# A change to a kernel

A Trainium2 kernel in raw Bass. Each change is traced through the code before it is run; then its result is given, and at the end why.

## The inputs

From the reference program:

~~~python
D_MODEL = 1024
BATCH = 1
SEQ = 256
DEPTH = 2
N_A_LAYERS = DEPTH // 2
N_B_LAYERS = DEPTH - N_A_LAYERS
D_FF = 2816
A_HEADS = 8
A_KEY_DIM = 128
A_VAL_DIM = D_MODEL // A_HEADS
A_FORGET_DIM = A_HEADS * A_KEY_DIM
A_VAL_WIDTH = A_HEADS * A_VAL_DIM
A_IN_WIDTH = 2 * A_FORGET_DIM + 2 * A_VAL_WIDTH
A_CHUNK = 64
B_WINDOWS = (128, 512, 2048)
B_DILATIONS = (1, 4, 16)
B_GROUPS = 3
B_HEADS = 16
B_HEAD_DIM = D_MODEL // B_HEADS
B_QKV_WIDTH = B_GROUPS * B_HEADS * B_HEAD_DIM
B_BLOCK = 128
NUM_BUCKETS = 32
MAX_DISTANCE = 2048
EPS = 1e-6
N_A_LAYERS_2 = DEPTH // 2
N_B_LAYERS_2 = DEPTH - N_A_LAYERS_2
HEAD_DIM = 64
SB_HEADS = D_MODEL // HEAD_DIM
SWA_Q_HEADS = D_MODEL // HEAD_DIM
SWA_KV_HEADS = 4
SWA_GROUP = SWA_Q_HEADS // SWA_KV_HEADS
WINDOW = 128
Q_BLOCK = 128
ROPE_THETA = 10000.0
RMS_EPS = 1e-6
FFN_RES_SCALE = 0.5
_drawn_inputs = setup_inputs
def setup_inputs(seed=0):
    out = dict(first_inputs(seed))
    for name, value in second_inputs(seed + 1).items():
        if name != "x":
            out[name + "_2"] = value
    return out
def setup_inputs(seed=0):
    import zlib
    import numpy as np
    out = dict(_drawn_inputs(seed))
    spreads = {}
    factors = {'k_gain': 3.381,
     'b_q_gain': 3.607,
     'ffn1_norm_2': 6.31,
     'mix_norm_2': 4.928,
     'ffn2_norm_2': 7.312,
     'kv_norm_2': 8.0,
     'swa_sinks_2': 166.074,
     'final_norm_2': 23.987}
    for name, (base, spread) in spreads.items():
        noise = np.random.default_rng([zlib.crc32(name.encode()), seed]).standard_normal(out[name].shape)
        drawn = base * np.exp(spread * noise) if base else spread * noise
        out[name] = __import__('jax').numpy.asarray(drawn.astype(out[name].dtype))
    for name, factor in factors.items():
        out[name] = (out[name] * factor).astype(out[name].dtype)
    return out
~~~

## The kernel

This version passes the check below. Parts that the changes do not touch are left out, as marked.

~~~python
import math
from contextlib import ExitStack
import numpy as np
import concourse.bass as bass
from concourse import mybir
ALU = mybir.AluOpType
ACT = mybir.ActivationFunctionType
AX = mybir.AxisListType
F32 = mybir.dt.float32
F32R = mybir.dt.float32r
I32 = mybir.dt.int32
P = 128
T = 256
D = 1024
KC = D // P
FF = 2816
FC = FF // P
FPAIRS = FC // 2
W2 = 2 * P
NPAIR = KC // 2
# ... lines 21 to 27 left out
GROUPS = 3
# ... lines 29 to 33 left out
SWAPPED = 1
A_HEADS = 8
LEVELS = 8
HALF_BLOCK = P // 2
# ... lines 38 to 40 left out
HALVES = {
    "k8": ((0, 4 * W2, 4), (4 * W2, 4 * W2, 4)),
    "k11": ((0, 6 * W2, 6), (6 * W2, 5 * W2, 5)),
}
SLOT = FC // 2 * W2
HALF = 6 * W2
# ... lines 47 to 54 left out
CONST_AT = {}
# ... lines 56 to 60 left out
def constants():
    c = np.zeros((P, CONST_COLS), np.float32)
    def put(name, value):
        at, width = CONST_AT[name]
        c[:value.shape[0], at:at + width] = value.reshape(value.shape[0], width)
# ... lines 66 to 78 left out
    for half in range(2):
# ... lines 80 to 89 left out
    half = HD // 2
# ... lines 91 to 103 left out
def build_program(nc, io, upto=None):
# ... lines 105 to 107 left out
    def sem(name):
        return ctx.enter_context(nc.semaphore(name))
# ... lines 110 to 113 left out
    fills = [NPAIR]
# ... lines 115 to 119 left out
    for layer in layers:
        if layer.startswith("ffn"):
            stage(f"up{layer[3:]}", "k8", 2 * FPAIRS)
            stage(f"down{layer[3:]}", "k11", 2 * NPAIR, 2)
        if layer == "hgrn":
            stage("hgrn", "k8", 4 * A_HEADS // 2)
        if layer == "dil":
            stage("dil", "k8", 3 * GROUPS * HEADS // 4)
        if layer == "stick":
            stage("stick", "k8", 3 * HEADS // 4)
        if layer == "swa_kv":
            stage("swa_kv", "k8", 2)
        if layer == "swa":
            stage("swa", "k8", HEADS // 4)
        if layer in ("hgrn", "dil", "stick", "swa"):
            stage(f"{layer}_out", "k8", NPAIR)
# ... lines 136 to 160 left out
    update_of = {name: e for e, (name, _) in enumerate(updates)}
    LAST = len(updates) - 1
    g_before, k_before = [], []
    for e in range(LAST + 1):
        g_before.append(KC * sum(u[0] == "g" for _, us in updates[:e] for u in us))
        k_before.append(KC * sum(u[0] == "k" for _, us in updates[:e] for u in us))
# ... lines 167 to 169 left out
    raw = sb("raw", [P, 4, HALF])
# ... lines 171 to 194 left out
    CONSTS = CONST_AT["hg_mask"][0]
    cst = sb("cst", [P, CONSTS])
# ... lines 197 to 199 left out
    q_gain = sb("q_gain", [P, GROUPS])
    lb = sb("lb", [P, A_HEADS])
    oml = sb("oml", [P, A_HEADS])
    ln_oml = sb("ln_oml", [P, A_HEADS])
    lbt = sb("lbt", [P, 4, A_HEADS])
    eps = sb("eps", [P, 1])
    sinks = sb("sinks", [P, HEADS])
    r = sb("r", [P, 2, T])
    ms = sb("ms", [P, T])
    ms_ln = sb("ms_ln", [P, T])
    r0 = sb("r0", [P, T])
    r_col = sb("r_col", [P, P])
    r_diag = sb("r_diag", [P, P])
    newton = sb("newton", [P, 2, T])
    sq = sb("sq", [P, 2 * T])
    acc = sb("acc", [P, 2 * T])
    sq_two = sb("sq_two", [P, 2 * T])
    sq_last = newton.rearrange("p c t -> p (c t)")
    squares_of = (acc, sq, sq_two, sq_last)
    def const(name):
        at, width = CONST_AT[name]
        return cst[:, at:at + width]
    flat = lambda t: t.rearrange("p c t -> p (c t)")
    ident, ones = const("ident"), const("ones")
    region = ExitStack()
    hT = sb("hT", [P, FC, 2, T], F32R, region)
    gate = sb("gate", [P, 2 * T], F32, region)
    gate_e = sb("gate_e", [P, 2 * T], F32, region)
    gate_s = sb("gate_s", [P, 2 * T], F32, region)
    gate_r = sb("gate_r", [P, 2 * T], F32, region)
    h = sb("h", [P, 2 * T], F32, region)
    kv_t = sb("kv_t", [P, 2 * T], F32, region)
    kv_c = sb("kv_c", [P, 2 * T], F32, region)
    kv_s = sb("kv_s", [P, 2 * T], F32, region)
    kdup = sb("kdup", [P, KV_HEADS, T], F32, region)
    v2 = sb("v2", [P, 2, KV_HEADS * HD], F32, region)
    rope = sb("rope", [P, 2, T], F32, region)
    swa_mask = sb("swa_mask", [P, T], F32, region)
    region.close()
    init = ExitStack()
    x_in = sb("x_in", [P, T // P, D], F32, init)
    rows_in = sb("rows_in", [P, P], F32, init)
    out_sb = sb("out_sb", [P, T // P, D], F32, init)
    init.close()
    bias_dram = nc.dram_tensor("bias_by_distance", (GROUPS * HEADS * P * ROW,), F32, kind="Internal").ap()
    ps = ctx.enter_context(nc.psum_tensor("ps", [P, 8, 2 * T], F32))
    UP_BANKS, DOWN_BANKS = (3, 0), (3, 5)
    X_BANKS = (0, 1, 5, 6)
    OUT_TURNED = (0, 1, 2, 7)
    BANK_LAST = 3
    BANK_SUM = 2
    OUT_BANKS = {"hgrn_out": (0, 1, 6, 7), "dil_out": (0, 1, 2, 6), "stick_out": (0, 1, 2, 5), "swa_out": (0, 1, 2, 6)}
    def out_before(name):
        return (NPAIR - 1) * [n for n in OUT_BANKS if n in stages].index(name)
    w_arrived = [sem(f"w_arrived{q}") for q in range(4)]
    hi_done = sem("hi_done")
    lo_done = sem("lo_done")
    slot_done = sem("slot_done")
    first_half_done = sem("first_half_done")
    evac_done = sem("evac_done")
# ... lines 260 to 266 stand in the diff
    aux_ready = sem("aux_ready")
    lb_steps = sem("lb_steps")
    lb_exp = sem("lb_exp")
    lb_ready = sem("lb_ready")
    eps_ready = sem("eps_ready")
    bias_in, bias_masked, bias_made, bias_copied, bias_stored = [sem(n) for n in ("bias_in", "bias_masked", "bias_made", "bias_copied", "bias_stored")]
    xhi_done = sem("xhi_done")
    xg_ready = sem("xg_ready")
    xk_ready = sem("xk_ready")
    sq_done = sem("sq_done")
    acc_done = sem("acc_done")
    ss_ready = sem("ss_ready")
    ms_ready = sem("ms_ready")
    ms_ln_done = sem("ms_ln_done")
    r0_ready = sem("r0_ready")
    newton_a = sem("newton_a")
    newton_b = sem("newton_b")
    r_ready = sem("r_ready")
    r_col_ready = sem("r_col_ready")
    gate_copied = sem("gate_copied")
    h_copied, h_made = sem("h_copied"), sem("h_made")
    gate_made = sem("gate_made")
    half_added = sem("half_added")
    gate_exp = sem("gate_exp")
    gate_den = sem("gate_den")
    gate_ln = sem("gate_ln")
    sig_ready = sem("sig_ready")
    gr_done = sem("gr_done")
    gs_done = sem("gs_done")
    hhi_done = sem("hhi_done")
    hT_ready = sem("hT_ready")
    out_ready = sem("out_ready")
    o_ready = sem("o_ready")
    final_y = sem("final_y")
    final_turned = sem("final_turned")
    final_copied = [sem(f"final_copied{t}") for t in range(T // P)]
    out_stored = sem("out_stored")
    def at(st, i, j):
        return st["base"] + j + 2 * i, st["base"] // 2 + i, j
    def ahead_of(st, i, j):
        n, n2, par = at(st, i, j)
        if isinstance(i, int):
            return n + 2, n2 + 1, par, kinds[n + 2] if n + 2 < len(kinds) else None
        return n + 2, n2 + 1, par, st["kind"]
    def first_to_last(eng, count, body):
        body(0)
        with eng.Fori(1, count - 1) as i:
            body(i)
        body(count - 1)
    def bank_of(fill):
        return ps[:, fill % 2, :]
    def pair(ap):
        return ap.rearrange("p (c t) -> p c t", c=2)
    def r_of(e):
        return r[:, e % 2:e % 2 + 1, :].broadcast_to([P, 2, T])
    def hidden(i, part):
        return hT[:, bass.ds(2 * i, 2), part, :]
    def wide(bank, part):
        return ps[:, bank:bank + 2, T * part:T * (part + 1)]
    x_flat = flat(x[:, :, :])
    xpair = lambda m: x_flat[:, 2 * T * m:2 * T * (m + 1)]
    operand = {"g": (xg_hi, xg_lo), "k": (xk_hi, xk_lo)}
    ffn_weights = [(io["ffn_w_in"][layer, k], io["ffn_w_out"][layer, k]) for layer in range(2) for k in range(2)]
    ffn_weights += [(io[f"ffn{k}_w_in_2"][layer], io[f"ffn{k}_w_out_2"][layer]) for layer in range(2) for k in (1, 2)]
    order = [name for name in stages if name in reads]
    before = dict(zip(order[1:], order))
# ... lines 333 to 368 left out
    HG_TICKS = HG_SLOTS + NPAIR
# ... lines 370 to 397 left out
    def hg_cols(hd):
        return slice(T * (hd % 2), T * (hd % 2 + 1))
# ... lines 400 to 427 left out
        sem(n) for n in ("dl_scored", "dl_biased", "dl_neg", "dl_exp", "dl_rd", "dl_sc0", "dl_sc1")]
# ... lines 429 to 432 left out
    DL_TICKS = DL_SLOTS + NPAIR
# ... lines 434 to 449 left out
    def dl_qk_number(t):
        u, j, _ = dl_slot(t)
# ... lines 452 to 461 left out
    def dl_rows(a, g):
        odd = (a + (g == SWAPPED)) % 2
        return slice(HD * odd, HD * (odd + 1))
# ... lines 465 to 476 left out
    sk_hi = sb("sk_hi", [P, 6 * T], F32R, region)
    sk_lo = sb("sk_lo", [P, 6 * T], F32R, region)
    region.close()
    sk_const = sem("sk_const")
    sk_hid, sk_lod = sem("sk_hid"), sem("sk_lod")
    sk_z, sk_abs, sk_ex, sk_ln, sk_spd, sk_sum, sk_wr = [sem(n) for n in ("sk_z", "sk_abs", "sk_ex", "sk_ln", "sk_spd", "sk_sum", "sk_wr")]
    sk_pv, sk_ohi = [sem(n) for n in ("sk_pv", "sk_ohi")]
    SK_UNITS = HEADS // 4
    SK_QK = 2 * SK_UNITS
    SK_SLOTS = SK_QK + SK_UNITS
    SK_TICKS = SK_SLOTS + NPAIR
    SK_BANK, SK_OUT = 2, 6
    sk_all = ps[:, SK_BANK:SK_BANK + 4, :].rearrange("p b n -> p (b n)")[:, T:7 * T]
    def sk_first(ap, odd):
        return ap[:, T + 2 * T * odd:3 * T + 2 * T * odd].rearrange("p (a t) -> p a t", a=2)
    def sk_second(ap, odd):
        return ap[:, 5 * T * odd:5 * T * odd + T].rearrange("p (a t) -> p a t", a=2)
    def sk_scores_at(t):
        return [u for u in range(SK_UNITS) if t == 2 * u + 2]
    def sk_sums_at(t):
        return [u for u in range(SK_UNITS) if t == 2 * u + 4]
    def sk_values_at(t):
        return [u for u in range(SK_UNITS) if t == SK_QK + u + 1]
    kv_rope_in = sem("kv_rope_in")
    kv_rot, kv_cos, kv_sin, kv_sum, kv_dup, kv_dupd = [
        sem(n) for n in ("kv_rot", "kv_cos", "kv_sin", "kv_sum", "kv_dup", "kv_dupd")]
    KV_ROT, KV_DUP = 6, 5
    def rope_of(which):
        return rope[:, which:which + 1, :].broadcast_to([P, 2, T])
    region = ExitStack()
    sw_t = sb("sw_t", [P, 2, 2 * T], F32, region)
    sw_c = sb("sw_c", [P, 2, 2 * T], F32, region)
    sw_q = sb("sw_q", [P, 2, 2 * T], F32, region)
    sw_s = sb("sw_s", [P, 2 * T], F32, region)
    sw_S = sb("sw_S", [P, 2, 6 * T], F32, region)
    sw_PT = sb("sw_PT", [P, 6 * T], F32, region)
    sw_max, sw_nmax, sw_sum, sw_sink, sw_den, sw_rcp = [
        sb(n, [P, 2, 2, 4], F32, region) for n in ("sw_max", "sw_nmax", "sw_sum", "sw_sink", "sw_den", "sw_rcp")]
    sw_oT = [sb(f"sw_oT{n}", [P, KC, T], F32R, region) for n in range(2)]
    region.close()
    sw_rot, sw_cos, sw_sin, sw_qr, sw_scored, sw_masked, sw_neg, sw_dm, sw_exp, sw_snk = [
        sem(n) for n in ("sw_rot", "sw_cos", "sw_sin", "sw_qr", "sw_scored", "sw_masked", "sw_neg", "sw_dm", "sw_exp", "sw_snk")]
    sw_dn, sw_rd, sw_sc0, sw_sc1, sw_turned, sw_PTd, sw_pv, sw_ohi, sw_even = [
        sem(n) for n in ("sw_dn", "sw_rd", "sw_sc0", "sw_sc1", "sw_turned", "sw_PTd", "sw_pv", "sw_ohi", "sw_even")]
    SW_UNITS = HEADS // 4
    SW_TICKS = SW_UNITS + NPAIR
    SW_BANK, SW_OUT = 3, 7
    def sw_scores(a, tile):
        c, odd = divmod(a, 2)
        return ps[:, SW_BANK + odd, T * c:T * (c + 1)] if tile else ps[:, SW_BANK + 2, P * a:P * (a + 1)]
    def sw_biased(u, a, tile):
        S = sw_S[:, u % 2, :]
        return S[:, T * a:T * (a + 1)] if tile else S[:, 4 * T + P * a:4 * T + P * (a + 1)]
    sw_turn = ps[:, SW_BANK:SW_BANK + 3, :].rearrange("p b n -> p (b n)")
    def sw_keys0(ap, a):
        return ap[:, T * a:T * (a + 1)]
    def sw_keys1(ap, a):
        return ap[:, 4 * T + P * a:4 * T + P * (a + 1)]
    def sw_at(t, offset):
        return [u for u in range(SW_UNITS) if u + offset == t]
# ... lines 537 to 543 stand in the diff
                sp.wait_ge(lo_done, 2 * n + half + 1)
                sp.dma_start(raw[:, 2 * par + half, :size].rearrange("p (k w) -> p k w", w=W2),
                             source(k, k + chunks)).then_inc(w_arrived[2 * par + half], 16)
                k += chunks
        def columns(w):
            v = w.rearrange("(k p) n -> p k n", p=P)
            return lambda col, k0=0: lambda a, b: v[:, k0 + a:k0 + b, bass.ds(col, W2)]
# ... lines 551 to 557 stand in the diff
            with sp.Fori(0, NPAIR) as i:
                load(*at(st, i, 0), "k11", w_out(i * W2))
                load(*at(st, i, 1), "k11", w_out(i * W2, FC // 2))
        def twos(name, col, skip=0, count=None):
            st = {**stages[name], "base": stages[name]["base"] + 2 * skip}
            w, first = col
            take = columns(w)
            with sp.Fori(0, (count or st["count"]) // 2) as i:
                for j in range(2):
                    load(*at(st, i, j), "k8", take(2 * W2 * i + (first + W2 * j)))
        def rows_of(name, w):
            st = stages[name]
            with sp.Fori(0, NPAIR // 2) as i:
                for j in range(2):
                    n, _, par = at(st, i, j)
                    for half in range(2):
                        sp.wait_ge(lo_done, 2 * n + half + 1)
                        sp.dma_start(raw[:, 2 * par + half, :D], w[bass.ds(4 * P * i + P * (2 * j + half), P), :]).then_inc(w_arrived[2 * par + half], 16)
        def two_units(name, sources):
            st = stages[name]
            per = len(sources)
            with sp.Fori(0, HEADS // 8) as v:
                for j, (w, first) in enumerate(2 * sources):
                    load(*at(st, per * v + j // 2, j % 2), "k8", columns(w)(2 * W2 * v + (first + W2 * (j // per))))
        def units(name, sources):
            st = stages[name]
            per = len(sources)
            with sp.Fori(0, HEADS // 4) as u:
                for j, (w, first) in enumerate(sources):
                    load(*at(st, per // 2 * u + j // 2, j % 2), "k8", columns(w)(W2 * u + first))
        for layer in layers:
            if layer.startswith("ffn"):
                ffn(int(layer[3:]))
            if layer == "hgrn":
                two_units("hgrn", [(io["a_w_in"][0], D * part) for part in range(3)])
                twos("hgrn", (io["a_w_in"][0], 3 * D), 3 * A_HEADS // 4, D // W2)
                rows_of("hgrn_out", io["a_w_out"][0])
            if layer == "dil":
                two_units("dil", [(w, D * g) for g in range(GROUPS) for w in (io["b_w_q"][0], io["w_kv"])]
                          + [(io["w_kv"], QKV + D * g) for g in range(GROUPS)])
                rows_of("dil_out", io["b_w_o"][0])
            if layer == "stick":
                units("stick", [(io["sb_w_qkv_2"][0], 0), (io["sb_w_qkv_2"][0], D)])
                twos("stick", (io["sb_w_qkv_2"][0], 2 * D), HEADS // 4, D // W2)
                rows_of("stick_out", io["sb_w_o_2"][0])
            if layer == "swa_kv":
                twos("swa_kv", (io["kv_w_2"], 0))
            if layer == "swa":
                twos("swa", (io["swa_w_q_2"][0], 0))
                rows_of("swa_out", io["swa_w_o_2"][0])
        for t in range(T // P):
            sp.wait_ge(final_copied[t], t + 1)
            sp.dma_start(io["out"][0, P * t:P * (t + 1), :], out_sb[:, t, :]).then_inc(out_stored, 16)
        sp.wait_ge(out_stored, 16 * (T // P))
    @block.tensor
    def _(pe):
        pe.sem_inc(slot_done, 2)
        pe.sem_inc(first_half_done, 2)
        def products(n, n2, par, kind, hi, lo, fill, bank, wait_x=None, mid=None):
            pe.wait_ge(evac_done, fill + 1)
            k = 0
            total = sum(chunks for _, _, chunks in HALVES[kind])
            for half, (_, _, chunks) in enumerate(HALVES[kind]):
                pe.wait_ge(lo_done, 2 * n + half + 5)
                for k in range(k, k + chunks):
                    if wait_x:
                        pe.wait_ge(wait_x[0], wait_x[1] + k + 1)
                    for m in range(2):
                        out = ps[:, bank, T * m:T * (m + 1)]
                        w = slice(W2 * k + P * m, W2 * k + P * (m + 1))
# ... lines 628 to 636 left out
        def value_products(n, n2, par, kind, hi, lo, fill, bank, mid=None):
            pe.wait_ge(evac_done, fill + 1)
            k = 0
            total = sum(chunks for _, _, chunks in HALVES[kind])
            for half, (_, _, chunks) in enumerate(HALVES[kind]):
                pe.wait_ge(lo_done, 2 * n + half + 5)
                for k in range(k, k + chunks):
                    for tt in range(T // P):
                        out, tok = ps[:, bank, W2 * tt:W2 * (tt + 1)], slice(P * tt, P * (tt + 1))
                        w = slice(W2 * k, W2 * (k + 1))
# ... lines 647 to 655 left out
        def wide_products(n, n2, par, kind, moving, fill, bank, waits, first=True, last=True, chunk0=0, mid=None):
# ... lines 657 to 659 left out
            total = sum(chunks for _, _, chunks in HALVES[kind])
            for half, (_, _, chunks) in enumerate(HALVES[kind]):
                pe.wait_ge(lo_done, 2 * n + half + 5)
                for k in range(k, k + chunks):
# ... lines 664 to 666 left out
                    for m in range(2):
                        out = ps[:, bank + m, :]
                        w = slice(W2 * k + P * m, W2 * k + P * (m + 1))
# ... lines 670 to 677 left out
        def sum_squares(e):
            pe.wait_ge(acc_done, NPAIR * (e + 1))
            nc.tensor.matmul(ps[:, BANK_SUM, 0:T], ones, acc[:, 0:T], start=True, stop=False)
            nc.tensor.matmul(ps[:, BANK_SUM, 0:T], ones, acc[:, T:2 * T], start=False, stop=True).then_inc(ss_ready, 1)
        def ffn(f):
            st, e = stages[f"up{f}"], reads[f"up{f}"]
            def body(i, waits):
                for j in range(2):
                    sums = waits and j == 1 and norms[f"up{f}"] != norms.get(before.get(f"up{f}"))
                    wide_products(*at(st, i, j), "k8", xg, st["fill"] + j + 2 * i, UP_BANKS[j], waits,
                                  mid=(lambda: sum_squares(e)) if sums else None)
            body(0, {k: (xg_ready, g_before[e] + k + 1) for k in range(KC)})
            with pe.Fori(1, FPAIRS) as i:
                body(i, {})
            st = stages[f"down{f}"]
            with pe.Fori(0, NPAIR // 2) as i:
                for m in range(2):
                    for j in range(2):
                        k0, k1 = FC // 2 * j, FC // 2 * (j + 1)
                        needs = {2 * q: (hT_ready, FPAIRS * f + q + 2) for q in range(FPAIRS) if k0 <= 2 * q + 1 and 2 * q < k1}
                        waits = {max(k - k0, 0): w for k, w in needs.items()}
                        wide_products(*at(st, 2 * i + m, j), "k11", hT, st["fill"] + m + 2 * i, DOWN_BANKS[m], waits,
                                      first=j == 0, last=j == 1, chunk0=FC // 2 * j)
        def out_slot(name, m, oT, o_base, mid):
            st = stages[name]
            n, par, banks = st["base"] + m, m % 2, OUT_BANKS[name]
            def chunk(k, c):
                out, w = ps[:, banks[c // 2], T * (c % 2):T * (c % 2 + 1)], slice(D * (k % 2) + P * c, D * (k % 2) + P * (c + 1))
# ... lines 706 to 710 left out
            for half in range(2):
                k = 2 * m + half
                pe.wait_ge(lo_done, 2 * n + half + 5)
                pe.wait_ge(o_ready, o_base + k + 1)
                if m < NPAIR - 1:
# ... lines 716 to 720 left out
            if m == NPAIR - 1:
# ... lines 722 to 730 left out
        def hgrn():
# ... lines 732 to 735 left out
            def late(t):
# ... lines 737 to 743 left out
                for hd in hg_heads(t, 4):
                    par, col = hd // 2 % 2, slice(P * (hd % 2), P * (hd % 2 + 1))
# ... lines 746 to 756 left out
                for hd in hg_heads(t, 3):
# ... lines 758 to 763 left out
                    for half in range(2):
# ... lines 765 to 772 left out
                        for n in range(2):
                            at0 = HG_OWN + P * half + HALF_BLOCK * n
                            own = slice(first + P * half + HALF_BLOCK * n, first + P * half + HALF_BLOCK * (n + 1))
                            nc.tensor.matmul(hg_all[HALF_BLOCK * n:HALF_BLOCK * (n + 1), at0:at0 + HALF_BLOCK], hg_k[:, par, own], hg_q[:, par, own],
# ... lines 777 to 783 left out
            for t in range(HG_TICKS):
                n = st["base"] + t
                if t < HG_QFI and t % 3 == 2:
                    value_products(n, n // 2, n % 2, "k8", xg_hi, xg_lo, st["fill"] + t, t % 2)
                elif t < HG_SLOTS:
                    products(n, n // 2, n % 2, "k8", xg_hi, xg_lo, st["fill"] + t, t % 2,
# ... lines 790 to 812 left out
        def dil():
            st, e, ek = stages["dil"], reads["dil"], reads["dil"] - 1
            def steps(point):
# ... lines 816 to 840 left out
                for hd in dl_due(point, DL_TURN):
# ... lines 842 to 848 left out
                    for g in range(GROUPS):
                        for out, own in ((T * g, dl_blocks(S, P)[:, g, :]), (T * g + P, dl_blocks(S, T)[:, g, 0:P]),
                                         (GROUPS * T + P * g, dl_blocks(S, T)[:, g, P:T])):
                            tr = nc.tensor.transpose(dl_ps[:, out:out + P], own, ident)
                    tr.then_inc(dl_turned, 1)
                for hd in dl_due(point, DL_SCORES):
# ... lines 855 to 861 left out
                    own, alone = ((hd, 0), (hd, SWAPPED)), ((hd, 2),)
                    if dl_paired(hd):
                        alone = () if a % 2 else ((hd, 2), (hd + 1, 2))
                    for pairs in (own, alone):
# ... lines 866 to 873 left out
            for t in range(DL_TICKS):
                if t < DL_SLOTS:
# ... lines 876 to 878 left out
                    if values:
                        value_products(n, n // 2, n % 2, "k8", hi, lo, st["fill"] + t, t % 2, mid=lambda: steps(2 * t))
                    else:
                        products(n, n // 2, n % 2, "k8", hi, lo, st["fill"] + t, t % 2,
# ... lines 883 to 890 left out
        def stick():
# ... lines 892 to 904 left out
            def late(t):
                for u in sk_scores_at(t):
# ... lines 907 to 911 left out
                    for c in range(2):
                        for scores, at0 in ((sk_first, 0), (sk_second, P)):
                            for odd in range(2):
                                rows, first = slice(HD * odd, HD * (odd + 1)), T * c + at0
# ... lines 916 to 936 left out
            for t in range(SK_TICKS):
                n = st["base"] + t
                if SK_QK <= t < SK_SLOTS:
                    value_products(n, n // 2, n % 2, "k8", xg_hi, xg_lo, st["fill"] + t, t % 2, mid=lambda: early(t))
                elif t < SK_SLOTS:
                    products(n, n // 2, n % 2, "k8", xg_hi, xg_lo, st["fill"] + t, t % 2,
# ... lines 943 to 950 left out
        def swa_kv():
            st, e = stages["swa_kv"], reads["swa_kv"]
            for j in range(2):
                if j == 0:
                    products(st["base"], st["base"] // 2, 0, "k8", xk_hi, xk_lo, st["fill"], 0, wait_x=(xk_ready, k_before[e]))
                    sum_squares(e)
                else:
                    value_products(st["base"] + 1, st["base"] // 2, 1, "k8", xk_hi, xk_lo, st["fill"] + 1, 1)
# ... lines 959 to 965 left out
        def swa():
# ... lines 967 to 972 left out
                    if u > 2:
                        pe.wait_ge(o_ready, 24 + 2 * (u - 2))
                    nc.tensor.matmul(ps[:, SW_OUT, :], const("rot"), sw_t[:, u % 2, :], start=True, stop=True).then_inc(sw_rot, 1)
                for u in sw_at(t, 3):
                    pe.wait_ge(sw_sc0, u + 1)
                    pe.wait_ge(sw_sc1, u + 1)
                    if u + 1 < SW_UNITS:
                        pe.wait_ge(sw_masked, 8 * (u + 2))
                    for a in range(4):
                        for tile in range(2):
                            nc.tensor.transpose(sw_keys0(sw_turn, a)[:, P * tile:P * (tile + 1)], sw_biased(u, a, tile)[:, 0:P], ident)
                        tr = nc.tensor.transpose(sw_keys1(sw_turn, a), sw_biased(u, a, 1)[:, P:T], ident)
                    tr.then_inc(sw_turned, 1)
            def late(t):
                for u in sw_at(t, 3):
                    pe.wait_ge(sw_PTd, u + 1)
                    if u:
                        pe.wait_ge(o_ready, 24 + 2 * u)
                    pe.wait_ge(sw_sin, min(u + 3, SW_UNITS))
                    for c in range(2):
                        for tile, probs in enumerate((sw_keys0, sw_keys1)):
                            for odd in range(2):
                                mm = nc.tensor.matmul(ps[HD * odd:HD * (odd + 1), SW_OUT, T * c + P * tile:T * (c + 1)],
                                                      v2[:, tile, HD * u:HD * (u + 1)], probs(sw_PT, 2 * c + odd),
                                                      start=c == 0 and tile == 0, stop=tile == 1, tile_position=(0, HD * odd),
                                                      skip_group_check=True)
                    mm.then_inc(sw_pv, 1)
                for u in sw_at(t, 1):
                    pe.wait_ge(sw_qr, u + 1)
                    if u > 1:
                        pe.wait_ge(sw_PTd, u - 1)
                    if u:
                        pe.wait_ge(sw_masked, 8 * u)
                    for a, tile in ((0, 0), (1, 1), (2, 0), (3, 1), (0, 1), (1, 0), (2, 1), (3, 0)):
                        c, odd = divmod(a, 2)
                        rows, first = slice(HD * odd, HD * (odd + 1)), T * c + P * tile
                        keys = T if tile else P
                        if (a, tile) == (1, 0):
                            pe.wait_ge(sw_even, u + 1)
                        mm = nc.tensor.matmul(sw_scores(a, tile), sw_q[rows, u % 2, first:first + P], kdup[rows, u, 0:keys],
                                              start=True, stop=True, tile_position=(rows.start, 0))
                        if (a, tile) == (2, 0):
                            mm.then_inc(sw_even, 1)
                    mm.then_inc(sw_scored, 1)
            pe.wait_ge(kv_dupd, 1)
            pe.wait_ge(evac_done, stages["swa_kv"]["fill"] + 1 + 3)
            for t in range(SW_TICKS):
                if t < SW_UNITS:
                    n = st["base"] + t
                    products(n, n // 2, n % 2, "k8", xg_hi, xg_lo, st["fill"] + t, t % 2,
                             wait_x=(xg_ready, g_before[e]) if t == 0 else None, mid=lambda: early(t))
                    if t == 0:
                        sum_squares(e)
                elif t < SW_UNITS + 2:
                    out_slot("swa_out", t - SW_UNITS, sw_oT, 24, lambda: early(t))
                else:
                    early(t)
                    out_slot("swa_out", t - SW_UNITS, sw_oT, 24, lambda: late(t))
                if t < SW_UNITS + 2:
                    late(t)
# ... lines 1033 to 1046 stand in the diff
            if layer == "hgrn":
                hgrn()
            if layer == "dil":
                dil()
            if layer == "stick":
                stick()
            if layer == "swa_kv":
                swa_kv()
            if layer == "swa":
                swa()
        def turned(chunks):
            for c in chunks:
                pe.wait_ge(final_y, c + 1)
                for t in range(T // P):
                    tr = nc.tensor.transpose(ps[:, OUT_TURNED[2 * t + c // 4], P * (c % 4):P * (c % 4 + 1)],
                                             fin[:, c, P * t:P * (t + 1)], ident)
            return tr
        def summed(squared, first):
            for t in range(T // P):
                for c in range(2):
                    mm = nc.tensor.matmul(ps[:, BANK_LAST, t:t + 1], squared[:, T * c + P * t:T * c + P * (t + 1)], ones[:, 0:1],
                                          start=first and t == 0 and c == 0, stop=not first and c == 1, skip_group_check=True)
            return mm
        turned(range(KC - 2))
        pe.wait_ge(acc_done, NPAIR * LAST + NPAIR - 1)
        summed(acc, True)
        pe.wait_ge(sq_done, (NPAIR - 1) * (LAST + 1))
        summed(sq_last, False).then_inc(ss_ready, 1)
        turned(range(KC - 2, KC)).then_inc(final_turned, 1)
# ... lines 1076 to 1084 stand in the diff
                return
            wider = isinstance(n, int) and n > 1 and kind == "k11" != kinds[n - 2]
            for half in halves:
                off, size, _ = HALVES[kind][half]
                act.wait_ge(slot_done if half or wider else first_half_done, n + 1)
                act.wait_ge(w_arrived[2 * par + half], 16 * n2 + 16)
                nc.scalar.activation(whi[:, par, off:off + size], raw[:, 2 * par + half, :size], ACT.Copy).then_inc(hi_done, 1)
        def high_x(e, m, fill):
            act.wait_ge(evac_done, fill + 3)
            for which, col in updates[e][1]:
                for c in range(2 * m, 2 * m + 2):
                    nc.scalar.activation(operand[which][0][:, c, :], x[:, c, :], ACT.Copy,
                                         scale=gains[:, col + c:col + c + 1]).then_inc(xhi_done, 1)
            act.wait_ge(acc_done, NPAIR * e)
            if m == 0 and e:
                act.wait_ge(ss_ready, e)
            nc.scalar.activation(squares_of[m][:, :], xpair(m), ACT.Square).then_inc(sq_done if m else acc_done, 1)
            for c in range(2 * m, 2 * m + 2) if e == LAST else ():
                col = GAIN["final_norm_2"] + c
                nc.scalar.activation(fin[:, c, :], x[:, c, :], ACT.Copy, scale=gains[:, col:col + 1]).then_inc(final_y, 1)
        def norm(e, cols=T):
            act.wait_ge(ms_ready, e + 1)
            nc.scalar.activation(ms_ln[:, 0:cols], ms[:, 0:cols], ACT.Ln).then_inc(ms_ln_done, 1)
            act.wait_ge(ms_ln_done, e + 1)
            nc.scalar.activation(r0[:, 0:cols], ms_ln[:, 0:cols], ACT.Exp, scale=-0.5).then_inc(r0_ready, 1)
        def stage_norm(name):
            if norms[name] != norms.get(before.get(name)):
                norm(norms[name])
        def ffn(f):
            st = stages[f"up{f}"]
            def body(i):
                p = FPAIRS * f + i
                split_high(*ahead_of(st, i, 0), (0,))
                first = isinstance(i, int) and i == 0
                act.wait_ge(slot_done, at(st, i, 0)[0] + 3)
                act.wait_ge(gr_done, p + 1)
                nc.scalar.activation(pair(gate[:, :]), wide(UP_BANKS[0], 0), ACT.Copy).then_inc(gate_copied, 1)
                split_high(*ahead_of(st, i, 0), (1,))
                if first:
                    stage_norm(f"up{f}")
                act.wait_ge(gate_made, p + 1)
                nc.scalar.activation(gate_e[:, :], gate[:, :], ACT.Exp, scale=-1.0).then_inc(gate_exp, 1)
                split_high(*ahead_of(st, i, 1), (0,))
                act.wait_ge(gate_den, p + 1)
                nc.scalar.activation(gate_e[:, :], gate_e[:, :], ACT.Ln).then_inc(gate_ln, 1)
                act.wait_ge(gate_ln, p + 1)
                nc.scalar.activation(gate_s[:, :], gate_e[:, :], ACT.Exp, scale=-1.0).then_inc(sig_ready, 1)
                act.wait_ge(slot_done, at(st, i, 1)[0] + 3)
                act.wait_ge(hT_ready, p + 1)
                nc.scalar.activation(pair(h[:, :]), wide(UP_BANKS[1], 0), ACT.Copy).then_inc(h_copied, 1)
                split_high(*ahead_of(st, i, 1), (1,))
                act.wait_ge(h_made, p + 1)
                nc.scalar.activation(hidden(i, 0), pair(h[:, :]), ACT.Copy).then_inc(hhi_done, 1)
            first_to_last(act, FPAIRS, body)
            st = stages[f"down{f}"]
            if f == 1:
                act.wait_ge(bias_stored, 16 * BIAS_STORES)
            for m in range(NPAIR):
                split_high(*ahead_of(st, m, 0))
# ... lines 1144 to 1146 left out
        def out_slot(name, m):
            st = stages[name]
            for pair_of in range(NPAIR) if m == NPAIR - 1 else ():
                high_x(update_of[name], pair_of, st["fill"] + pair_of)
            split_high(*ahead_of(st, m // 2, m % 2))
        def hgrn():
# ... lines 1153 to 1194 left out
            act.dma_start(hg_mask[:, :, :].rearrange("p l t -> p (l t)"), io["consts"][:, at_mask:at_mask + (LEVELS - 1) * P]).then_inc(hg_mask_in, 16)
            for t in range(HG_TICKS):
# ... lines 1197 to 1204 left out
                if t < HG_SLOTS:
# ... lines 1206 to 1220 left out
                    if j == 1:
# ... lines 1222 to 1234 left out
                        for a in range(2):
                            hd, cols = 2 * u + a, slice(T * a, T * (a + 1))
                            ex = nc.scalar.activation(hg_k[:, u % 2, cols], ck[:, cols], ACT.Exp, scale=-1.0, bias=ln_oml[:, hd:hd + 1])
                        ex.then_inc(hg_s, 1)
                        act.wait_ge(hg_s, 3 * u + 2)
                        for a in range(2):
                            hd, cols = 2 * u + a, slice(T * a, T * (a + 1))
                            lf = nc.scalar.activation(c[:, cols], c[:, cols], ACT.Ln, scale=oml[:, hd:hd + 1], bias=lb[:, hd:hd + 1])
# ... lines 1243 to 1245 left out
                    if j == 2:
# ... lines 1247 to 1251 left out
                        for tt in range(T // P):
                            op = nc.scalar.activation(hg_v[:, u % 2, tt, :], bank_of(st["fill"] + t)[:, W2 * tt:W2 * (tt + 1)], ACT.Copy,
# ... lines 1254 to 1331 left out
        def stick():
# ... lines 1333 to 1337 left out
            def late(t):
                for u in sk_scores_at(t):
# ... lines 1340 to 1344 left out
                    for odd in range(2):
                        own = slice(3 * T * odd, 3 * T * (odd + 1))
                        nc.scalar.activation(sk_e[:, own], sk_e[:, own], ACT.Ln, bias=1.0).then_inc(sk_ln, 1)
                    if u:
                        act.wait_ge(sk_sum, u)
                    for odd in range(2):
                        own = slice(3 * T * odd, 3 * T * (odd + 1))
                        act.wait_ge(sk_spd, 2 * u + odd + 1)
                        nc.scalar.activation(sk_hi[:, own], sk_sp[:, own], ACT.Copy).then_inc(sk_hid, 1)
# ... lines 1354 to 1369 left out
        def swa_kv():
            st = stages["swa_kv"]
            cos = CONST_AT["cos"][0]
            act.dma_start(rope[:, :, :].rearrange("p a t -> p (a t)"), io["consts"][:, cos:cos + 2 * T]).then_inc(kv_rope_in, 16)
            mask = CONST_AT["swa_mask"][0]
            act.dma_start(swa_mask[:, :], io["consts"][:, mask:mask + T]).then_inc(kv_rope_in, 16)
# ... lines 1376 to 1417 left out
        for half in range(2):
# ... lines 1419 to 1422 left out
        act.dma_start(cst[:, own:], io["consts"][:, own:CONSTS]).then_inc(const_late, 16)
        for name in GAIN:
            if name != "norm_gain":
                n = int(np.prod(io[name].shape)) // P
# ... lines 1427 to 1429 left out
        act.dma_start(aux_in[2 * A_HEADS:2 * A_HEADS + 1, :], io["a_out_gain"]).then_inc(late_arrived, 16)
        for n, name in enumerate(("k_gain", "b_q_gain")):
            src = bass.AP(io[name].tensor, 0, [[HD, GROUPS], [0, 2], [1, HD]])
            first = 2 * A_HEADS + 1 + GROUPS * n
            act.dma_start(aux_in[first:first + GROUPS, :].rearrange("g (a d) -> g a d", a=2), src).then_inc(late_arrived, 16)
        act.dma_start(sinks[:, :], bass.AP(io["swa_sinks_2"].tensor, 0, [[0, P], [1, HEADS]])).then_inc(late_arrived, 16)
        act.dma_start(rbx[0:BUCKETS, :], io["rel_bias"]).then_inc(bias_in, 16)
        at_onehot = CONST_AT["onehot"][0]
        act.dma_start(onehot[:, :], io["consts"][0:BUCKETS + 1, at_onehot:]).then_inc(bias_in, 16)
# ... lines 1439 to 1457 left out
    def _(dve):
        dve.sem_inc(lo_done, 4)
        dve.sem_inc(evac_done, 2)
        def split_low(n, n2, par, kind, halves=(0, 1)):
            if kind is None:
                return
            for half in halves:
                off, size, _ = HALVES[kind][half]
                dve.wait_ge(hi_done, 2 * n + half + 1)
                nc.vector.tensor_tensor(wlo[:, par, off:off + size], raw[:, 2 * par + half, :size],
                                        whi[:, par, off:off + size].bitcast(F32), ALU.subtract).then_inc(lo_done, 1)
# ... lines 1469 to 1483 left out
        def norm(e, between=None, cols=T, bank=BANK_SUM):
            dve.wait_ge(ss_ready, e + 1)
            nc.vector.tensor_scalar(ms[:, 0:cols], ps[:, bank, 0:cols], 1.0 / D, EPS, ALU.mult, ALU.add).then_inc(ms_ready, 1)
# ... lines 1487 to 1489 left out
            nc.vector.scalar_tensor_tensor(newton[:, 0, 0:cols], r0[:, 0:cols], -0.5, r0[:, 0:cols], ALU.mult, ALU.mult).then_inc(newton_a, 1)
            dve.wait_ge(newton_a, e + 1)
            nc.vector.tensor_tensor(newton[:, 1, 0:cols], newton[:, 0, 0:cols], ms[:, 0:cols], ALU.mult).then_inc(newton_b, 1)
            dve.wait_ge(newton_b, e + 1)
            nc.vector.scalar_tensor_tensor(r[:, e % 2, 0:cols], newton[:, 1, 0:cols], 1.5, r0[:, 0:cols], ALU.add, ALU.mult).then_inc(r_ready, 1)
# ... lines 1495 to 1514 left out
        def scaled_values(out, fill):
            for tt in range(T // P):
                op = nc.vector.tensor_scalar(out[:, tt, :], bank_of(fill)[:, W2 * tt:W2 * (tt + 1)], r_col[:, tt:tt + 1], None, ALU.mult)
            op.then_inc(evac_done, 1)
        def ffn(f):
            st, e = stages[f"up{f}"], reads[f"up{f}"]
            def body(i):
                p = FPAIRS * f + i
# ... lines 1523 to 1542 left out
            first_to_last(dve, FPAIRS, body)
            st, e = stages[f"down{f}"], update_of[f"down{f}"]
            for m in range(NPAIR):
                split_low(*ahead_of(st, m, 0))
                dve.wait_ge(slot_done, at(st, m, 1)[0] + 3)
                nc.vector.scalar_tensor_tensor(pair(xpair(m)), wide(DOWN_BANKS[m % 2], 1), 0.5, pair(xpair(m)), ALU.mult, ALU.add).then_inc(half_added, 1)
                dve.wait_ge(half_added, NPAIR * f + m + 1)
# ... lines 1550 to 1553 left out
        def out_slot(name, m):
            st, e = stages[name], update_of[name]
            for pair_of in range(NPAIR) if m == NPAIR - 1 else ():
                if pair_of < NPAIR - 1:
# ... lines 1558 to 1563 left out
            if m == NPAIR - 1:
                low_x(e, m)
            split_low(*ahead_of(st, m // 2, m % 2))
        def hgrn():
# ... lines 1568 to 1616 left out
            for t in range(HG_TICKS):
                if t < HG_SLOTS:
# ... lines 1619 to 1649 left out
                    else:
# ... lines 1651 to 1654 left out
                        for a in range(2):
                            cols = slice(T * a, T * (a + 1))
                            op = nc.vector.tensor_tensor_scan(c[:, cols], hg_keep[:, :], c[:, cols], 0.0, ALU.mult, ALU.add)
# ... lines 1658 to 1660 left out
                        for a in range(2):
                            hd, cols = 2 * u + a, slice(T * a, T * (a + 1))
                            nc.vector.scalar_tensor_tensor(ck[:, cols], ck[:, cols], ln_oml[:, hd:hd + 1], c[:, cols],
# ... lines 1664 to 1688 left out
        def dil():
            st, e, ek = stages["dil"], reads["dil"], reads["dil"] - 1
            def steps(point):
                slot = dl_projected(point)
                if slot is not None and not dl_slot(slot)[2]:
                    n, (u, j, _) = dl_qk_number(slot), dl_slot(slot)
# ... lines 1695 to 1713 left out
                for hd in dl_due(point, DL_SCALE):
# ... lines 1715 to 1717 left out
                    own = dl_S[:, hd % 2, 0:GROUPS * T]
                    nc.vector.tensor_scalar(own, own, dl_rcp[:, hd % 2, 1:2], None, ALU.mult).then_inc(dl_sc1, 1)
# ... lines 1720 to 1763 left out
        def stick():
            st, e = stages["stick"], reads["stick"]
            def late(t):
                for u in sk_scores_at(t):
                    for odd in range(2):
                        own = slice(3 * T * odd, 3 * T * (odd + 1))
                        dve.wait_ge(sk_ln, 2 * u + odd + 1)
                        nc.vector.scalar_tensor_tensor(sk_sp[:, own], sk_all[:, own], 0.0, sk_e[:, own], ALU.max, ALU.add).then_inc(sk_spd, 1)
                    if u:
                        dve.wait_ge(sk_sum, u)
                    for odd in range(2):
                        own = slice(3 * T * odd, 3 * T * (odd + 1))
                        dve.wait_ge(sk_hid, 2 * u + odd + 1)
                        nc.vector.tensor_tensor(sk_lo[:, own], sk_sp[:, own], sk_hi[:, own].bitcast(F32), ALU.subtract).then_inc(sk_lod, 1)
# ... lines 1778 to 1824 left out
        def swa():
# ... lines 1826 to 1857 left out
            def last(t):
                for u in sw_at(t, 2):
# ... lines 1860 to 1865 left out
                    own = sw_S[:, u % 2, 0:4 * T].rearrange("p (a k) -> p a k", a=4)
                    nc.vector.tensor_tensor(own, own, sw_rcp[:, u % 2, 1, :].unsqueeze(2).broadcast_to([P, 4, T]), ALU.mult).then_inc(sw_sc1, 1)
# ... lines 1868 to 1912 left out
        norm(LAST, cols=T // P, bank=BANK_LAST)
        dve.wait_ge(final_turned, 1)
        for half in range(2):
# ... lines 1916 to 1918 left out
    def _(pool):
        pool.sem_inc(gr_done, 1)
        pool.sem_inc(hT_ready, 1)
        def add_squares(e, m):
            pool.wait_ge(acc_done, NPAIR * e + m)
            pool.wait_ge(sq_done, (NPAIR - 1) * e + m)
            nc.gpsimd.tensor_tensor(acc[:, :], acc[:, :], squares_of[m][:, :], ALU.add).then_inc(acc_done, 1)
        def ffn(f):
            st, e = stages[f"up{f}"], reads[f"up{f}"]
            pool.wait_ge(r_ready, e + 1)
            with pool.Fori(0, FPAIRS) as i:
                p = FPAIRS * f + i
# ... lines 1931 to 1937 left out
            for m in range(1, NPAIR - 1 if update_of[f"down{f}"] == LAST else NPAIR):
                add_squares(update_of[f"down{f}"], m)
        def out_stage(name):
            for m in range(1, NPAIR):
# ... lines 1942 to 1979 left out
        def dil():
            st = stages["dil"]
            for point in range(2 * DL_TICKS):
                for hd in dl_due(point, DL_SCALE):
                    pool.wait_ge(dl_rd, hd + 1)
                    own = dl_S[:, hd % 2, GROUPS * T:]
                    nc.gpsimd.tensor_tensor(own, own, dl_rcp[:, hd % 2, 0:1].broadcast_to([P, GROUPS * P]), ALU.mult).then_inc(dl_sc0, 1)
# ... lines 1987 to 1994 left out
        def swa():
            st = stages["swa"]
            for u in range(SW_UNITS + 1):
# ... lines 1998 to 2002 left out
                if u:
                    pool.wait_ge(sw_rd, u)
                    own = sw_S[:, (u - 1) % 2, 4 * T:6 * T].rearrange("p (a k) -> p a k", a=4)
                    nc.gpsimd.tensor_tensor(own, own, sw_rcp[:, (u - 1) % 2, 0, :].unsqueeze(2).broadcast_to([P, 4, P]), ALU.mult).then_inc(sw_sc0, 1)
            out_stage("swa_out")
        for m in range(1, NPAIR):
# ... lines 2009 to 2035 left out
def kernel(**inputs):
# ... lines 2037 to 2042 left out
    arrays["consts"] = constants()
    io = {name: nc.dram_tensor(f"in_{name}", a.shape, F32, kind="ExternalInput").ap() for name, a in arrays.items()}
    io["out"] = nc.dram_tensor("out", (1, T, D), F32, kind="ExternalOutput").ap()
    build_program(nc, io)
    result = run_bass_kernel_spmd(nc, [{f"in_{name}": a for name, a in arrays.items()}], core_ids=[0])
    return result.results[0]["out"]
~~~

## The check

Each version is built for the chip and then run in the instruction-level simulator with its race detector on. The run must end, and the outputs must be finite and agree with the reference within bounds. A version can fail by a data race, a semaphore race, a deadlock, NaN or inf, wrong values, a read of memory that it has not written, or a refusal by the build. The simulator fills memory that was never written with NaN and refuses most reads of bytes that still belong to an earlier tile.

## Change 1, to the kernel above

~~~diff
--- before.py
+++ after.py
@@ -260,7 +260,8 @@
     const_in = sem("const_in")
     const_late = sem("const_late")
     rows_arrived, late_arrived, late_turned = sem("rows_arrived"), sem("late_arrived"), sem("late_turned")
-    x_arrived = sem("x_arrived")
+    x_arrived = [sem(f"x_arrived{m}") for m in range(NPAIR)]
+    ones_in = sem("ones_in")
     x_turned = sem("x_turned")
     rows_turned = sem("rows_turned")
     gains_ready = sem("gains_ready")
@@ -537,7 +538,21 @@
     block = ctx.enter_context(nc.Block())
     @block.sync
     def _(sp):
-        sp.dma_start(x_in[:, :, :], io["x"].rearrange("b (t p) d -> p (b t) d", p=P)).then_inc(x_arrived, 16)
+        def load_x(m):
+            cols = slice(2 * P * m, 2 * P * (m + 1))
+            sp.dma_start(x_in[:, :, cols], io["x"].rearrange("b (t p) d -> p (b t) d", p=P)[:, :, cols]).then_inc(x_arrived[m], 16)
+        def first_load(half):
+            _, size, chunks = HALVES["k8"][half]
+            w = ffn_weights[0][0].rearrange("(k p) n -> p k n", p=P)
+            sp.wait_ge(lo_done, half + 1)
+            sp.dma_start(raw[:, half, :size].rearrange("p (k w) -> p k w", w=W2),
+                         w[:, chunks * half:chunks * (half + 1), 0:W2]).then_inc(w_arrived[half], 16)
+        load_x(0)
+        load_x(1)
+        first_load(0)
+        load_x(2)
+        load_x(3)
+        first_load(1)
         def load(n, n2, par, kind, source):
             k = 0
             for half, (_, size, chunks) in enumerate(HALVES[kind]):
@@ -551,7 +566,9 @@
         def ffn(f):
             w_in, w_out = [columns(w) for w in ffn_weights[f]]
             st = stages[f"up{f}"]
-            with sp.Fori(0, FPAIRS) as i:
+            if f == 0:
+                load(*at(st, 0, 1), "k8", w_in(FF))
+            with sp.Fori(1 if f == 0 else 0, FPAIRS - (f == 0)) as i:
                 load(*at(st, i, 0), "k8", w_in(i * W2))
                 load(*at(st, i, 1), "k8", w_in(i * W2 + FF))
             st = stages[f"down{f}"]
@@ -1033,14 +1050,15 @@
         pe.wait_ge(const_in, 16)
         pe.wait_ge(rows_arrived, 16)
         nc.tensor.transpose(ps[:, BANK_SUM, 0:FIRST_ROWS], rows_in[0:FIRST_ROWS, :], ident[0:FIRST_ROWS, 0:FIRST_ROWS]).then_inc(rows_turned, 1)
-        pe.wait_ge(x_arrived, 16)
         for m in range(NPAIR):
+            pe.wait_ge(x_arrived[m], 16)
             for c in range(2):
                 for t in range(T // P):
                     tr = nc.tensor.transpose(ps[:, X_BANKS[m], T * c + P * t:T * c + P * (t + 1)],
                                              x_in[:, t, P * (2 * m + c):P * (2 * m + c + 1)], ident)
             tr.then_inc(x_turned, 1)
         pe.wait_ge(gains_ready, 1)
+        pe.wait_ge(ones_in, 16)
         for layer in layers:
             if layer.startswith("ffn"):
                 ffn(int(layer[3:]))
@@ -1076,9 +1094,10 @@
     @block.scalar
     def _(act):
         own = CONST_AT["blk64"][0]
-        act.dma_start(cst[:, 0:own], io["consts"][:, 0:own]).then_inc(const_in, 16)
         rows = lambda name, n: bass.AP(io[name].tensor, 0, [[P, n], [1, P]])
+        act.dma_start(cst[:, 0:P], io["consts"][:, 0:P]).then_inc(const_in, 16)
         act.dma_start(rows_in[0:FIRST_ROWS, :], rows("norm_gain", FIRST_ROWS)).then_inc(rows_arrived, 16)
+        act.dma_start(cst[:, P:own], io["consts"][:, P:own]).then_inc(ones_in, 16)
         nc.scalar.preload_act_table_set("natural_log_exp_and_others")
         def split_high(n, n2, par, kind, halves=(0, 1)):
             if kind is None:
~~~

### Trace

1. The hunks in order.
   - Hunk 1: `x_arrived` becomes four semaphores, and `ones_in` is new.
   - Hunk 2: the SP queue's single x load becomes `load_x(0..3)`, each 256 columns of `x_in`. `first_load(0)` sits between them and `first_load(1)` after them; they write `raw[:, 0]` and `raw[:, 1]` and increment `w_arrived[0]` and `w_arrived[1]`.
   - Hunk 3: `ffn(0)` on SP loads slot (0, 1) before the loop. The loop bounds become `sp.Fori(1 if f == 0 else 0, FPAIRS - (f == 0))`.
   - Hunk 4: PE waits for `x_arrived[m]` inside the m loop, and for `ones_in` before the layers.
   - Hunk 5: ACT's constant load is cut into `cst[:, 0:P]` (`const_in`) and `cst[:, P:own]` (`ones_in`), with `rows_in` between them.

2. Coverage of x. `cols = slice(2 * P * m, 2 * P * (m + 1))` gives 0:256, 256:512, 512:768 and 768:1024. PE for m reads `x_in[:, t, P * (2 * m + c):P * (2 * m + c + 1)]`. For m=0 that is columns 0:256, and for m=3 it is 768:1024. Each group is covered by its own load. Each semaphore has one DMA adding 16 and one wait for 16, so no partial completions of two transfers mix. The Trainium skill's DMA page warns about a semaphore shared by transfers in flight, and this form avoids that. Both sides of the DMA have the shape [128, 2, 256]. This part closes.

3. First weight load against the old loop trip. The old i=0, j=0 trip was `load(*at(st, 0, 0), "k8", w_in(0))`, with n=0, n2=0, par=0.
   - Half 0: wait `lo_done` >= 1, write `raw[:, 0, :1024]`, take k chunks 0:4, increment `w_arrived[0]`.
   - Half 1: wait >= 2, write `raw[:, 1, :1024]`, take chunks 4:8, increment `w_arrived[1]`.

   `first_load(half)` waits `half + 1`, writes `raw[:, half, :size]`, takes `chunks * half:chunks * (half + 1)` (0:4 or 4:8) and columns 0:W2, and increments `w_arrived[half]`. These agree if up0 is the stage with base 0. The definition of `layers` is left out, but `ffn_weights[0][0]` is layer 0's first input weight. `dve.sem_inc(lo_done, 4)` satisfies both waits at the start, so there is no cycle with the x loads. This closes.

4. Slot (0, 1). `load(*at(st, 0, 1), "k8", w_in(FF))` has n=1, n2=0, par=1. It waits `lo_done` >= 3 and >= 4, both met by the initial 4. `w_in(FF)` equals the old `w_in(i * W2 + FF)` at i=0. This closes.

5. Is the second argument of `Fori` a stop or a trip count? Three lines of the passing kernel settle it.
   - `first_to_last` runs `body(0)`, then `eng.Fori(1, count - 1)`, then `body(count - 1)`. With a stop and count=11 the trips are 0, then 1..9, then 10, which is eleven bodies. With a count the loop would run 1..10 and body 10 would run twice.
   - PE's ffn runs `body(0, ...)` and then `pe.Fori(1, FPAIRS)`. With a stop that is 1..10. With a count it is 1..11, and index 11 would address slots 22 and 23, which belong to down0.
   - Pool's `pool.Fori(0, FPAIRS)` gives eleven trips either way.

   The argument is therefore a stop.

6. The changed loop. `FPAIRS = FC // 2` with FC=22 is 11. For f=0 the bounds are `Fori(1, 10)`, so i = 1, 2, ..., 9. A middle trip, i=5, loads n=10 and n=11 with waits 21 to 24, as before. The last trip, i=9, loads n=18 and n=19. The trip i=10, slots n=20 and n=21, is issued nowhere: the code before the loop covers only i=0. For every other f the bounds are 0 and 11, so those are complete.

7. Does anything else stand in for n=20? SP goes straight on to the down0 loop, whose first load is `load(*at(st, 0, 0), "k11", w_out(0))`. `stage("up0", "k8", 2 * FPAIRS)` gives up0 22 slots, so down0 has base 22, n=22, n2=11, par=0. Its first wait is `sp.wait_ge(lo_done, 2 * n + half + 1)`, which is `lo_done` >= 45.

8. The value `lo_done` can reach. DVE adds 4 at the start and 1 per half split. Slots 0..19 give 4 + 40 = 44. Reaching 45 takes half 0 of slot 20, whose split waits `dve.wait_ge(hi_done, 2 * n + half + 1)`, that is `hi_done` >= 41. Slots 0..19 give `hi_done` 40.

9. The value of `w_arrived[0]`. Slot 20 is split on ACT in trip i=9 through `split_high(*ahead_of(st, i, 0), (0,))`, with n2 = 10. It waits `w_arrived[0]` >= 16*10 + 16 = 176. The even slots loaded are 0 (`first_load`), 2, 4, ..., 18, ten transfers, so `w_arrived[0]` stops at 160. The only further source is SP, which sits at `lo_done` >= 45.

10. The cycle is SP on `lo_done` 45 (at 44), DVE on `hi_done` 41 (at 40), ACT on `w_arrived[0]` 176 (at 160). ACT runs its queue in order, so nothing behind that wait can help. PE stops as well: slot 20 needs `lo_done` >= 2*20 + 0 + 5 = 45. Timing plays no part, so the hang is reached on every schedule that gets that far.

11. Could the split constant load fail earlier? The first transpose reads `ident` after `const_in`. `sum_squares` reads `ones`, and PE waits `ones_in` for 16 before any layer. The offsets in `CONST_AT` are left out; the name `ones_in` fits a layout with ident at 0:128. Readers of `cst[:, P:own]` on other engines before the layers, if any, are in left-out lines. In the printed lines, later reads of `ones` are on PE after this wait. `const("rot")` is also a PE read, and whether it lies before or after `own` does not alter this hunk's wait. No earlier fault is shown.

12. Could `first_load` race with another user of `raw`? ACT reads `raw[:, 0]` only after `w_arrived[0]` >= 16, and the next writer of it, n=2, waits `lo_done` >= 5, which is the low split of slot 0 half 0. The order is the old one, so this closes.

13. Weighing. The x and constant splits close in the printed lines. The certain fault is the shortened loop `FPAIRS - (f == 0)`, which treats a stop as a trip count and drops slots 20 and 21 of up0. The forecast is a hang late in the first FFN's up stage, with SP, ACT, DVE and PE all waiting and no output stored.

Verdict before the run: it deadlocks (chance of passing: 3 in 100).

### Result

The version deadlocked.

~~~text
DeadlockException: Deadlock detected!
simulate(): machine quiescent with 8 timeline(s) still parked — deadlock:
  Core 0: ACT waits for SP, SP waits for DVE, DVE waits for ACT.
  The program has branches, so an instruction said to be still to come may never run.
  Core 0: ACT is stuck at I-11310 (Activation, kernel.py:1110): w_arrived0 (Sem100) is 160 and must be >= 176. SP I-129 (DMACopy, kernel.py:560) would add 16, but comes 1 instruction after I-17568, where SP is stuck; 35 more instructions would add to it.
  Core 0: SP is stuck at I-17568 (FusedRegOps, just before kernel.py:560): lo_done (Sem105) is 44 and must be >= 45. DVE I-14179 (TensorTensor, kernel.py:1486) adds 1 on each pass of its loop, and DVE is stuck in that loop at I-14179; 387 more instructions would add to it.
  Core 0: DVE is stuck at I-14179 (TensorTensor, kernel.py:1486): hi_done (Sem104) is 40 and must be >= 41. ACT I-11310 (Activation, kernel.py:1110) adds 1 on each pass of its loop, and ACT is stuck in that loop at I-11310; 387 more instructions would add to it.
  Core 0: PL is stuck at I-16978 (TensorTensor, kernel.py:1951): gate_made (Sem148) is 9 and must be >= 10. DVE I-14187 (TensorTensor, kernel.py:1550) adds 1 on each pass of its loop, and DVE is stuck in that loop at I-14179; 22 more instructions would add to it.
  Core 0: PE is stuck at I-17772 (FusedRegOps, just before kernel.py:687): evac_done (Sem108) is 24 and must be >= 25
~~~

## Trying a fix

Steps 5 to 10 of the trace found this fault: `w_arrived0` at 160 of 176, `lo_done` at 44 of 45 and `hi_done` at 40 of 41 are its ACT, SP and DVE waits. The repair must issue trip 10 for slots 20 and 21, so the stop becomes `FPAIRS`.

~~~diff
--- before.py
+++ after.py
@@ -569,5 +569,5 @@
             if f == 0:
                 load(*at(st, 0, 1), "k8", w_in(FF))
-            with sp.Fori(1 if f == 0 else 0, FPAIRS - (f == 0)) as i:
+            with sp.Fori(1 if f == 0 else 0, FPAIRS) as i:
                 load(*at(st, i, 0), "k8", w_in(i * W2))
                 load(*at(st, i, 1), "k8", w_in(i * W2 + FF))
~~~

With stop `FPAIRS` the loop for f=0 runs i = 1 to 10. Together with `first_load` and the load of slot (0, 1), all 22 slots of up0 are loaded, so `w_arrived[0]` reaches 176 for slot 20. The waits before the loop are met by the initial 4. The remaining risk is a left-out reader of `cst[:, P:own]` on another engine that waits only for `const_in`, or a left-out use of `x_arrived`. Chance of passing: 88 in 100.

The patched version passed the check.

The run confirms the repair in the simulator; the patched version was not run on a chip. The patch cures the fault: the peeled loads plus trips 1 to 10 cover all 22 slots of up0. It adds no wait and gives up nothing of the change; the split x and constant loads stay. The printed lines show no other loop to mend.

## Why change 1 failed

The second argument of `Fori` is a stop, as `first_to_last` shows with `Fori(1, count - 1)` between `body(0)` and `body(count - 1)`. Peeling trip 0 moves the start and leaves the stop alone. Before the change, one loop from 0 to `FPAIRS` loaded every slot of up0.

A chip would hang too (not run): nothing can meet these waits, and the Trainium skill's page on debugging hangs names unsatisfiable semaphore waits as a cause.

The trace in hindsight. The forecast before the first run was right, and by the real cause. Steps 5 and 6 decided it, and the counts of steps 8 to 10 hold.

One side point of step 10 is imprecise: it has PE stop on `lo_done`. The need for 45 there is real, but the message parks PE on `evac_done`, at 24 with 25 needed.

Step 11 rested partly on the left-out `CONST_AT` layout, and step 3 on the left-out `layers`. The patched version keeps the split x and constant loads and passed, so the simulator met no fault in them; this settles nothing about the chip.

To carry over. When the first trip of a load loop is peeled off, settle from another loop in the same kernel whether the bound is a stop or a count, then list the last trip's slots and match them against the consumers' semaphore targets.
